# A change to a kernel

A Trainium2 kernel in raw Bass. Each change is traced through the code before it is run; then its result is given, and at the end why.

## The inputs

From the reference program:

~~~python
D_MODEL = 1024
BATCH = 1
SEQ = 256
DEPTH = 2
DEC_BATCH = 8
DEC_SEQ = 4
PAST_LEN = 1024
PAGE_SIZE = 128
N_EVEN = (DEPTH + 1) // 2
N_ODD = DEPTH // 2
D_FF = 2816
EPS = 1e-6
H_A = 8
DH_A = 64
H_IDX = 16
D_IDX = 64
TOPK_MAX = 256
IDX_Q_BLOCK = 64
H_B = 8
DH_B = 64
R_DECAY = 64
R_AAA = 64
R_GATE = 128
D_B_IN = 3 * H_B * DH_B + R_DECAY + R_AAA + R_GATE
LNX_EPS = 64e-5
H_C = 4
DK_C = 64
DV_C = 128
ROPE_BASE = 10000.0
H_D = 4
DK_D = 64
DV_D = 128
CONV_W = 4
CHUNK = 64
D_AB_IN = 3 * H_A * DH_A + H_IDX * D_IDX + D_IDX + H_IDX + D_B_IN
D_AB_OUT = H_A * DH_A + H_B * DH_B
D_CD_IN = 2 * H_C * DK_C + 2 * H_C * DV_C + 2 * H_D * DK_D + 2 * H_D * DV_D + 2 * H_D
D_CD_OUT = H_C * DV_C + H_D * DV_D
kernel_name = 'hybrid_dsa_rwkv7_retnet_mlstm_step'
F32 = jnp.float32
~~~

The reference program's inputs, by name, type and shape:

~~~text
x_prompt: float32 [1, 256, 1024]
x_sample: float32 [8, 4, 1024]
cache_k: float32 [1, 80, 128, 8, 64]
cache_v: float32 [1, 80, 128, 8, 64]
cache_kidx: float32 [1, 80, 128, 64]
state_rwkv: float32 [1, 8, 8, 64, 64]
state_shift: float32 [1, 8, 1792]
state_ret: float32 [1, 8, 4, 64, 128]
state_mlstm_C: float32 [1, 8, 4, 128, 64]
state_mlstm_n: float32 [1, 8, 4, 64]
state_mlstm_m: float32 [1, 8, 4]
state_conv: float32 [1, 8, 3, 512]
page_table: int32 [8, 8]
norm_g: float32 [2, 6, 1024]
ffn_wg: float32 [2, 2, 1024, 2816]
ffn_wu: float32 [2, 2, 1024, 2816]
ffn_wd: float32 [2, 2, 2816, 1024]
ab_w_in: float32 [1, 1024, 4432]
ab_w_out: float32 [1, 1024, 1024]
kidx_g: float32 [1, 64]
rwkv_mu: float32 [1, 1792]
rwkv_w0: float32 [1, 512]
rwkv_w2: float32 [1, 64, 512]
rwkv_a0: float32 [1, 512]
rwkv_a2: float32 [1, 64, 512]
rwkv_g2: float32 [1, 128, 512]
rwkv_kk: float32 [1, 512]
rwkv_ka: float32 [1, 512]
rwkv_rk: float32 [1, 8, 64]
rwkv_lnx_g: float32 [1, 512]
rwkv_lnx_b: float32 [1, 512]
cd_w_in: float32 [1, 1024, 3080]
cd_w_out: float32 [1, 1024, 1024]
ret_gn: float32 [1, 4, 128]
conv_w: float32 [1, 4, 512]
conv_b: float32 [1, 512]
mlstm_if_b: float32 [1, 2, 4]
mlstm_gn: float32 [1, 4, 128]
~~~

## The kernel

This version passes the check below. Parts that the changes do not touch are left out, as marked.

~~~python
from collections import namedtuple
from contextlib import ExitStack
import numpy as np
import concourse.bass as bass
from concourse import mybir
F32 = mybir.dt.float32
I32 = mybir.dt.int32
ALU = mybir.AluOpType
ACT = mybir.ActivationFunctionType
AX_X = mybir.AxisListType.X
P = 128
D_MODEL, D_FF = 1024, 2816
# ... lines 13 to 15 left out
NB, TS = 8, 4
NS = NB * TS
# ... lines 18 to 25 left out
class Chip:
    def __init__(self, nc, ctx, ins, outs):
        self.nc, self.ctx, self.ins, self.outs = nc, ctx, ins, outs
# ... lines 29 to 36 left out
        sb, sem = self.sb, self.sem
# ... lines 38 to 42 left out
        self.xscratch, self.xhi = self.two_types("x_hi", [P, KT, NT])
        self.xscratch2, self.xlo = self.two_types("x_lo", [P, KT, NT])
# ... lines 45 to 50 left out
        self.ring, self.ring_lo = self.two_types("ring", [P, RING, 2, KT, P])
        self.whi = nc.alloc_sbuf_tensor_at("pair_hi", [P, RING, 2, KT, P], F32R, offset=(nc.sbuf_top - size) // 32 * 32)
        self.down, self.down_lo = self.two_types("down", [P, DSLOTS, DK, P])
# ... lines 54 to 83 left out
    def sb(self, name, shape, dt=F32, ctx=None):
        return self.place(name, shape, dt, ctx)[0]
    def in_pair_hi(self, name, shape, slot):
        return self.nc.alloc_sbuf_tensor_at(name, shape, F32, offset=self.below_whi + slot * 2 * KT * P * 4)
    def two_types(self, name, shape, ctx=None):
        wide, offset = self.place(name, shape, F32, ctx)
        return wide, self.nc.alloc_sbuf_tensor_at(name + "_r", shape, F32R, offset=offset)
# ... lines 91 to 97 left out
    def sem(self, name):
        return self.ctx.enter_context(self.nc.semaphore(name))
# ... lines 100 to 190 left out
    def __init__(self, c, name, gain, ctx, scratch=None):
# ... lines 192 to 233 left out
    def __init__(self, c, name, yg, ysq, y2_last, factor, next_gain, ctx, scratch=None):
# ... lines 235 to 372 left out
def ffn_stage(c, f, pre, next_gain, prefetch):
# ... lines 374 to 381 left out
    with ExitStack() as ctx:
        def sb(n, shape, dt=F32):
            return c.sb(f"{n}{f}", shape, dt, ctx=ctx)
        hfree, hhi = c.two_types(f"hidden_hi{f}", [P, FT, NT], ctx)
        hidden, hlo = c.two_types(f"hidden{f}", [P, FT, NT], ctx)
# ... lines 387 to 600 left out
def recurrence(c, z, ymix, ymix_lo, idx, A, par, zlast, shared, pages, small, out):
    nc = c.nc
    S = {}
# ... lines 604 to 608 left out
        S[n] = c.stage_sem(n + "_rk")
    mu = par[:, 0:14]
    w0, a0, kkw, ka, rk, lng, lnb, omka = (par[:, 14 + 4 * j:18 + 4 * j] for j in range(8))
    wa2 = idx.cmask[:, :, :].rearrange("p a n -> p (a n)")
    shiftT = idx.shared_cols[:, 0:14 * NB].rearrange("p (j b) -> p j b", b=NB)
    seg = c.rstd
    spare = idx.wmask[:, :, :].rearrange("p a n -> p (a n)")
# ... lines 616 to 620 left out
    f1, f2, f3 = (shared[:, i * HP * NT:(i + 1) * HP * NT].rearrange("p (h t) -> p h t", h=HP) for i in range(3))
    rows8 = shared[0:8, 3 * HP * NT:3 * HP * NT + NT]
# ... lines 623 to 628 left out
    spare = idx.keys[:, :].rearrange("p b n -> p (b n)")
# ... lines 630 to 645 left out
    B = c.banks
# ... lines 647 to 678 left out
    def mixing(pool):
# ... lines 680 to 692 left out
        d = shared[:, 0:2 * (TP - 1)].rearrange("p (j t) -> p j t", j=2)
# ... lines 694 to 698 left out
        first = shared[:, 0:14].rearrange("p (j a) -> p j a", a=1)
        step(first, zz[:, :, 0:1], rates(0, 14, 1), ALU.mult)
        step(zz[:, :, 0:1], zz[:, :, 0:1], first, ALU.subtract)
        ds = shared[:, 0:14 * NS].rearrange("p (j n) -> p j n", j=14)
        d4 = shared[:, 0:14 * NS].rearrange("p (j b t) -> p j b t", j=14, t=TS)
# ... lines 704 to 709 left out
    def rows_load(sp):
        sp.wait_ge(A["op_sum"], 8)
        sp.dma_start(pair_rows, c.ins["pair_rows"]).then_inc(S["rows_loaded"], 16)
        sp.wait_ge(A["ms_done"], 1)
# ... lines 714 to 733 left out
    def inputs(dve, ln):
# ... lines 735 to 752 left out
        def scaled(slot_of, a):
            for q in range(2):
                for c0, c1, n in ((0, 4, L), (4, 5, NS)):
                    cols = slice(c0 * L, c0 * L + (c1 - c0) * n)
                    last = dve.tensor_tensor(BK[half(q), :, c0:c1, slot_of(q), 0:n],
# ... lines 758 to 1174 left out
            pe.wait_ge(S["yc_sq"], h + 1)
            mm = pe.matmul(B[6][0:8, 0:NT], pair_cols[:, h], f2[:, h], start=(h == 0), stop=(h == HP - 1))
        mm.then_inc(S["i0_sum"], 1)
        for h in range(2, HP):
            pe.wait_ge(S["ss_add"], h - 1)
            sample_state(h)
        def spread(h):
            if h >= 2:
                pe.wait_ge(S["var_used"], h - 1)
            pe.matmul(B[2 + h % 2][:, 0:NT], pair_rows[:, h], rows8, start=True, stop=True).then_inc(S["var_all"], 1)
        pe.wait_ge(S["yc_done"], HP)
        for n in (0, 1):
            for k_ in range(4):
                out.product(pe, n, k_)
        pe.wait_ge(S["inverse_done"], 2)
        for h in range(HP):
            spread(h)
        for n in (2, 3):
            for k_ in range(4):
                out.product(pe, n, k_)
        for k_ in range(4, KT):
            for n in range(4):
                out.product(pe, n, k_)
        pe.wait_ge(S["ss_add"], HP)
    return Recurrence(first_loads=first_loads, lora_loads=lora_loads, zeros=zeros, restricted_keys=restricted_keys, sample_decays=sample_decays, mixing=mixing, last_tokens=last_tokens, rates_taken=rates_taken, rows_load=rows_load, last_loads=last_loads, stores=stores,
                      inputs=inputs, chunks=chunks, decay_inputs=decay_inputs, decays_out=decays_out, rates_out=rates_out, decays_taken=decays_taken, decays=decays, chunks_out=chunks_out,
                      decay_products=decay_products, key_squares=key_squares, rate_products=rate_products, key_norms=key_norms, value_products=value_products,
                      chunk_products=chunk_products)
# ... lines 1203 to 1208 stand in the diff
PAST = 1024
NPG = 8
QW = KS + 8
ROUNDS = (6, 10, 14, 26, 28, 31, 33, 33, 33)
KEYS = PAST + NS
CHUNKS = ((0, 512), (512, 512), (PAST, NS))
SCALE_A = 64 ** -0.5
class IndexKeys:
    def __init__(self, c, ctx):
        self.table = c.sb("table", [1, NB * NPG], I32, ctx=ctx)
        self.keys = c.sb("index_keys", [P, NB, PAST], ctx=ctx)
        self.table_loaded, self.landed = c.stage_sem("table_loaded"), c.stage_sem("index_keys_landed")
        self.par_loaded = c.stage_sem("par_loaded_ds")
        self.kidg = c.sb("kidg", [P, 1], ctx=ctx)
        self.cmask = c.sb("cmask", [P, 2, TP], ctx=ctx)
        self.nmask, self.nmask32 = c.sb("nmask", [P, 9], ctx=ctx), c.sb("nmask32", [NS, NS], ctx=ctx)
# ... lines 1225 to 1231 stand in the diff
            self.numbers[b] = [sp.value_load(self.table[0:1, bass.ds(b * NPG + j, 1)], min_val=0, max_val=c.n_pool - 1) for j in range(NPG)]
def dsa_stage(c, z, vtok, ymix, ymix_lo, idx, pre, joined):
    nc = c.nc
    npairs, stream, first = 16, c.ins["w_ab"], c.pairs
    assert first % RING == 2
    z_done, v_sum, rt_ready, v_done = (
        c.stage_sem(n + "_ab") for n in ("z_done", "v_sum", "rt_ready", "v_done"))
    c.limit = nc.sbuf_top
    S = {n: c.stage_sem(n + "_ds") for n in (
        "ki_sq", "ki_sum", "ki_sd", "ki_done", "wi_done", "qi_done", "qz_zero", "qz_done",
        "ip_sum", "ip_rel", "ip_acc", "is_sum", "is_rel", "is_used", "is_out",
        "tp_max", "tp_rep", "mp_done", "q_moved", "ts_max", "ts_rep", "ms_done",
        "sp_sum", "ri_done", "nb_done", "sp_exp", "pn_done", "pt_sum", "pt_out", "op_sum", "op_out",
        "ks_sum", "ks_out", "mb_sum", "mb_done", "ss_nb", "ss_exp", "ss_norm", "st_sum", "st_out", "pv_sum", "pv_out", "kv_used")}
    kv_landed = [c.stage_sem(f"kv_landed{i}") for i in range(6)]
    S["par_loaded"] = idx.par_loaded
    with ExitStack() as ctx:
        def sb(n, shape, dt=F32):
            return c.sb(n + "_ds", shape, dt, ctx=ctx)
        table, kix = idx.table, idx.keys
        kidg, cmask, nmask, nmask32, esel, wmask, bsel = idx.kidg, idx.cmask, idx.nmask, idx.nmask32, idx.esel, idx.wmask, idx.bsel
        two_pages, rt, par = sb("two_pages", [P, 1024]), sb("rt", [P, 3]), sb("par", [P, 14 + 8 * HP])
# ... lines 1254 to 1265 stand in the diff
        rel4 = spare[:, 0:4 * 512].rearrange("p (u n) -> p u n", u=4)
        rel = rel4[:, 0:3]
        sc = spare[:, 3 * 512:3 * 512 + 2 * KEYS].rearrange("p (g n) -> p g n", g=2)
        kisq, kisd = (spare[:, 3 * 512 + i * NT:3 * 512 + (i + 1) * NT] for i in range(2))
        ip, work = ymix[:, 4:6, 0:TP], z[:, 10:12, 0:TP]
        mp = z[:, 8:10, 0:TP]
        above = ymix[0:NS, 4:8].rearrange("p a t -> p (a t)")[:, 0:KEYS]
        quarters = z[:, 10:16].rearrange("p a t -> p (a t)")
        iq, wq, sq = (quarters[:, i * QW:(i + 1) * QW] for i in range(3))
        moved, pa_, pb_ = (quarters[:, 3 * QW + i * KS:3 * QW + (i + 1) * KS] for i in range(3))
        n_above, n_equal, kth = (sb(n, [NS, 1]) for n in ("n_above", "n_equal", "kth"))
        xflat = c.xscratch[:, :].rearrange("p k t -> p (k t)")
        pa = xflat[:, 0:4 * TP].rearrange("p (a b t) -> p a b t", a=2, b=2)
        pa_flat = xflat[:, 0:4 * TP].rearrange("p (g n) -> p g n", g=2)
        pt = xflat[:, 4 * TP:8 * TP].rearrange("p (a b t) -> p a b t", a=2, b=2)
        mx, nb_, rs, ri = (sb(n, [P, 2, 2]) for n in ("mx", "nb", "rs", "ri"))
        mxs, nbs, rss, ris = (sb(n, [P, 2]) for n in ("mxs", "nbs", "rss", "ris"))
        pts = c.xscratch2[:, :].rearrange("p k t -> p (k t)")[:, 0:9 * 2 * P].rearrange("p (g j r) -> p g j r", g=2, j=9)
        ring_kv = c.ring[:, :].rearrange("p (s u) a k m -> p s (u a k m)", s=2)
        kix_kv = kix[:, :].rearrange("p (s b) n -> p s (b n)", s=2)
        slots = [ring_kv[:, 0], ring_kv[:, 1], kix_kv[:, 0], kix_kv[:, 1]]
        after_sc = 3 * 512 + 2 * KEYS
        PIECES = (0, 512, 1024, after_sc, after_sc + 512, after_sc + 1024)
# ... lines 1289 to 1297 stand in the diff
            if slot == 5:
                return eight_pages[:, j]
            return two_pages[:, (j - 6) * 512:(j - 5) * 512] if j >= 6 else spare[:, PIECES[j]:PIECES[j] + 512]
        B = c.banks
        q, k, qz_src, ki = z[:, 0:4], z[:, 4:8], z[:, 8:16], z[:, 30]
        def half(u):
            return slice(u * 64, u * 64 + 64)
        def quarter(s):
            return slice(s * NS, s * NS + NS)
        def sync(sp):
            def load(src, b, slot, js=range(NPG), signal=None):
                for j in js:
                    sp.dma_start(page_of(slot, j),
                                 c.ins[src][bass.ds(idx.numbers[b][j], 1)].rearrange("a p n -> (a p) n")).then_inc(kv_landed[slot if signal is None else signal], 16)
            def load_halves(src, b, slots_of, used):
                for u in range(2):
                    sp.wait_ge(S["kv_used"], used - 1 + u)
                    for e in range(2):
                        load(src, b + e, slots_of[b + e], range(4 * u, 4 * u + 4), 4 + u)
            send_pair_loop(c, sp, stream, RING, 3)
            send_pairs(c, sp, stream, 16, 2)
            for dst, src in ((idx.kidg[:, :], "kidg"), (idx.cmask[:, :, :], "cmask"), (idx.nmask[:, :], "nmask"), (idx.nmask32[:, :], "nmask32"),
                             (idx.esel[:, :], "esel"), (idx.wmask[:, :, :], "wmask"), (idx.bsel[:, :, :], "bsel")):
                sp.dma_start(dst, c.ins[src]).then_inc(idx.par_loaded, 16)
            sp.wait_ge(idx.table_loaded, 16)
            idx.read_numbers(sp, c, 0, 1, 2, 3)
            sp.wait_ge(c.pair_done, first + npairs)
            load("cache_k", 0, KEY_SLOTS[0])
            load("cache_v", 1, VALUE_SLOTS[1])
            idx.read_numbers(sp, c, 4, 5)
            for u in range(4):
                sp.wait_ge(S["is_sum"], 3 * u + 2)
                load("cache_k", 2 + u // 2, KEY_SLOTS[2 + u // 2], range(4 * (u % 2), 4 * (u % 2) + 4))
            sp.wait_ge(S["is_used"], 12)
            sp.wait_ge(c.pair_done, first + npairs + 2)
            load("cache_k", 1, KEY_SLOTS[1])
            load("cache_v", 0, VALUE_SLOTS[0])
            idx.read_numbers(sp, c, 6)
            idx.read_numbers(sp, c, 7)
            sp.wait_ge(v_done, 3)
            c.store(sp, c.outs["v_p"], vtok[:, 0:2])
            c.store(sp, c.outs["v_s"], vtok[0:NS, 2])
            c.store(sp, c.outs["k"], z[:, 4:8])
# ... lines 1341 to 1347 stand in the diff
                    load("cache_v", b, VALUE_SLOTS[b], range(4 * u, 4 * u + 4))
            rk.rows_load(sp)
            load_halves("cache_v", 6, VALUE_SLOTS, 10)
            sp.wait_ge(c.stored, 48)
            sp.wait_ge(S["ki_done"], 1)
            c.store(sp, c.outs["kidx"], ki[0:64])
            rk.last_loads(sp)
            rk.stores(sp)
            stores_done(c, sp)
        def gpsimd(pool):
            pool.wait_ge(z_done, 1)
            pool.memset(qi[:, :, :, :, :], 0.0).then_inc(S["qz_zero"], 1)
            pool.wait_ge(c.pair_done, first + npairs + 2)
            pool.wait_ge(S["qz_zero"], 1)
            pool.memset(qz[:, :, :, :], 0.0).then_inc(S["qz_zero"], 1)
            rk.first_loads(pool)
            pool.wait_ge(S["is_out"], 2)
            for s in range(4):
                pool.dma_start(iss[:, s * KS:(s + 1) * KS], iq[quarter(s), 0:KS]).then_inc(S["q_moved"], 16)
                pool.dma_start(iss[:, PAST + s * 8:PAST + s * 8 + 8], iq[quarter(s), KS:QW]).then_inc(S["q_moved"], 16)
            rk.mixing(pool)
            rk.zeros(pool)
            rk.restricted_keys(pool)
            rk.sample_decays(pool)
        def tensor(pe):
            def values_in(i, ks):
                project_values(c, pe, first + npairs, lambda i, mm: mm.then_inc(*((v_sum, 1) if i < 2 else (c.pair_done, 2))), (i,), ks)
            def index_scores(i):
# ... lines 1376 to 1404 left out
            def weigh(n):
                g, ch = n // 3, n % 3
                c0, w = CHUNKS[ch]
                pe.wait_ge(S["is_rel"], n + 1)
                if ch < 2:
                    for e in range(2):
                        mm = pe.matmul(B[5][quarter(2 * ch + e), 0:KS], wsel[:, g], rel[:, n % 3, e * KS:(e + 1) * KS],
# ... lines 1412 to 1418 left out
            for n in range(12):
                g, ch = n // 3, n % 3
                c0, w = CHUNKS[ch]
                if ch == 0:
                    pe.wait_ge(idx.landed, 16 * NB * NPG)
                if n >= 3:
                    pe.wait_ge(S["is_rel"], n - 2)
                for e in range(2):
                    b = 2 * g + e
                    rhs = kix[:, b, c0:c0 + w] if ch < 2 else ki[:, TP:NT]
                    mm = pe.matmul(B[2 + n % 3][64 * e:64 * e + 64, 0:w], qi[:, b].rearrange("p a h t -> p (a h t)"), rhs, start=True, stop=True)
                mm.then_inc(S["is_sum"], 1)
                if n >= 1:
                    weigh(n - 1)
            weigh(11)
            values_in(2, range(KT))
            def probs_out(h):
                pe.wait_ge(S["pn_done"], h + 1)
                if h >= 2:
                    pe.wait_ge(S["pt_out"], h - 1)
                for kt in range(2):
                    for t in range(2):
                        mm = pe.transpose(B[2 + h % 2][:, kt * TP + t * P:kt * TP + t * P + P], pa[:, h % 2, t, kt * P:kt * P + P], c.ident[:, :])
                mm.then_inc(S["pt_sum"], 1)
            def values(h):
                hp, p_ = h // 2, h % 2
                pe.wait_ge(S["pt_out"], h + 1)
                if h == 0:
                    pe.wait_ge(S["is_rel"], 12)
                if p_ == 0 and hp >= 1:
                    pe.wait_ge(S["op_out"], hp)
                for kt in range(2):
                    mm = pe.matmul(B[4][half(p_), 0:TP], vtok[:, kt, h * 64:h * 64 + 64], pt[:, h % 2, kt], start=(kt == 0), stop=(kt == 1))
                mm.then_inc(S["op_sum"], 1)
            def key_scores(g):
                if g == 0:
                    pe.wait_ge(S["qz_done"], 1)
                    pe.wait_ge(S["is_out"], 2)
                else:
# ... lines 1458 to 1465 stand in the diff
                            rhs = kb[:, 4 * ch:4 * ch + 4, h] if ch < 2 else k[:, h, TP:NT]
                            mm = pe.matmul(B[5 + ch][32 * (b % 4):32 * (b % 4) + 32, 0:w], qz[:, b, h], rhs, start=(h == 0), stop=(h == HP - 1))
                    if ch < 2:
                        mm.then_inc(S["kv_used"], 2)
                mm.then_inc(S["ks_sum"], 4)
            for h in range(8):
                if h == 0:
                    pe.wait_ge(S["mp_done"], 1)
                if h >= 2:
                    pe.wait_ge(S["sp_exp"], h - 1)
                out = [B[h % 2][:, t * TP:(t + 1) * TP] for t in range(2)]
                for t in range(2):
                    pe.matmul(out[t], q[half(h % 2), h // 2, t * P:(t + 1) * P], k[half(h % 2), h // 2, 0:TP], start=(t == 0), stop=False, skip_group_check=True)
                for t in range(2):
                    mm = pe.matmul(out[t], c.ident[:, :], mp[:, t], start=False, stop=True, skip_group_check=True)
                mm.then_inc(S["sp_sum"], 1)
                if h == 7:
                    key_scores(1)
                if h >= 1:
                    probs_out(h - 1)
                if h >= 2:
                    values(h - 2)
                if h == 2:
                    key_scores(0)
            probs_out(7)
            values(6)
            values(7)
            rk.decay_products(pe)
            pe.wait_ge(S["ms_done"], 1)
            pe.wait_ge(S["ks_out"], 6)
            for n in range(6):
                g, ch = n // 3, n % 3
# ... lines 1498 to 1504 stand in the diff
                for m in range(3):
                    n = 3 * g + m
                    if n >= 3:
                        pe.wait_ge(S["st_out"], n - 2)
                    for j in range(4 * m, min(4 * m + 4, 9)):
                        w = P if j < 8 else NS
                        mm = pe.transpose(B[m][0:w, (j - 4 * m) * P:(j - 4 * m + 1) * P], sc[:, g, j * P:j * P + w], c.ident[:, :])
                    mm.then_inc(S["st_sum"], 1)
            def heads_transposed(g):
                pe.wait_ge(S["pv_out"], g + 1)
                for h in range(HP):
                    mm = pe.transpose(B[6 * g][:, h * P:h * P + P], pa_flat[:, g, h * P:h * P + P], c.ident[:, :])
                mm.then_inc(S["pv_sum"], 1)
            def sample_values(seqs, js):
                g = seqs[0] // 4
                for j in js:
                    for b in seqs:
                        cols = slice(32 * (b % 4), 32 * (b % 4) + 32)
                        if j < NPG:
                            mm = pe.matmul(B[5 + g][cols, :], pts[:, g, j, cols], page_of(VALUE_SLOTS[b], j), start=(j == 0), stop=False)
                        else:
                            mm = pe.matmul(B[5 + g][cols, :], pts[0:NS, g, 8, cols], vtok[0:NS, 2, :], start=False, stop=True)
# ... lines 1527 to 1533 stand in the diff
            pe.wait_ge(v_done, 3)
            pages_landed(range(4))
            sample_values(range(4), range(4)).then_inc(S["kv_used"], 1)
            rk.rate_products(pe)
            weights_transposed(1)
            sample_values(range(4), range(4, 6))
            pe.wait_ge(S["st_out"], 5)
            rk.key_squares(pe)
            sample_values(range(4), range(6, NPG + 1)).then_inc(S["kv_used"], 2)
            pe.wait_ge(S["st_out"], 6)
            rk.rates_taken(pe)
            pages_landed((4, 5))
# ... lines 1546 to 1552 stand in the diff
            heads_transposed(1)
            rk.chunk_products(pe)
        def pt_out(act, h):
            act.wait_ge(S["pt_sum"], h + 1)
            if h >= 2:
                act.wait_ge(S["op_sum"], h - 1)
            act.activation(pt[:, h % 2], B[2 + h % 2][:, :].rearrange("p (k n) -> p k n", k=2), ACT.Copy).then_inc(S["pt_out"], 1)
        def scalar(act):
            pre.act_sd(act, B[6])
            act.wait_ge(z_done, 1)
            act.dma_start(idx.table[:, :], c.ins["table"]).then_inc(idx.table_loaded, 16)
            act.wait_ge(idx.table_loaded, 16)
            with act.Fori(0, NB) as b:
                for j in range(NPG):
                    page = act.value_load(idx.table[0:1, bass.ds(b * NPG + j, 1)], min_val=0, max_val=c.n_pool - 1)
                    act.dma_start(idx.keys[:, bass.ds(b, 1), j * P:(j + 1) * P].rearrange("p a n -> p (a n)"),
                                  c.ins["cache_i"][bass.ds(page, 1)].rearrange("a p n -> (a p) n")).then_inc(idx.landed, 16)
            def value_rows(i):
                n = TOK[i][1]
                if i < 2:
                    act.wait_ge(v_sum, i + 2)
                else:
                    act.wait_ge(c.pair_done, first + npairs + 2)
                act.activation(vtok[0:n, i], B[4 + i][0:n, :], ACT.Copy, scale=rt[0:n, i:i + 1]).then_inc(v_done, 1)
            act.wait_ge(z_done, npairs)
            act.activation(kisq[:, :], ki, ACT.Square).then_inc(S["ki_sq"], 1)
            act.wait_ge(v_sum, 1)
            for i, (t0, n) in enumerate(TOK):
# ... lines 1581 to 1600 left out
            def keys_out(g):
                for ch, (c0, w) in enumerate(CHUNKS):
                    act.wait_ge(S["ks_sum"], 4 * g + 4)
                    act.activation(sc[:, g, c0:c0 + w], B[5 + ch][:, 0:w], ACT.Copy).then_inc(S["ks_out"], 1)
# ... lines 1605 to 1624 left out
            rk.decay_inputs(act)
            rk.decays_out(act)
            for g in range(2):
                act.wait_ge(S["ss_nb"], g + 1)
                act.activation(sc[:, g], sc[:, g], ACT.Exp, scale=SCALE_A, bias=nbs[:, g:g + 1], accum_out=rss[:, g:g + 1]).then_inc(S["ss_exp"], 1)
            def weights_out(g):
                for m in range(3):
                    act.wait_ge(S["st_sum"], 3 * g + m + 1)
                    if m < 2:
                        act.activation(pts[:, g, 4 * m:4 * m + 4], B[m][:, :].rearrange("p (j r) -> p j r", j=4), ACT.Copy).then_inc(S["st_out"], 1)
                    else:
                        act.activation(pts[0:NS, g, 8], B[m][0:NS, 0:P], ACT.Copy).then_inc(S["st_out"], 1)
            def values_out(g):
                act.wait_ge(S["kv_used"], NB + 2 * g + 3)
                act.activation(pa_flat[:, g], B[5 + g][:, :], ACT.Copy).then_inc(S["pv_out"], 1)
            weights_out(0)
            rk.rates_out(act)
            weights_out(1)
            rk.decays(act)
            values_out(0)
            values_out(1)
            rk.chunks_out(act)
        def vector(dve):
            def ln(ins):
                c.link(dve, "dve", ins)
            project_dve(c, dve, z, z_done, npairs, npairs + 2, first, pre)
            dve.wait_ge(S["par_loaded"], 112)
            dve.wait_ge(S["ki_sd"], 1)
# ... lines 1653 to 1658 stand in the diff
            dve.wait_ge(S["qz_zero"], 1)
            for p_ in range(2):
                last = dve.tensor_copy(qi[half(p_), :, p_], qz_src[half(p_), :, TP:NT].rearrange("p h (b t) -> p b h t", t=TS))
            last.then_inc(S["qi_done"], 1)
            ln(dve.tensor_copy(ip[:, :, :], cmask[:, :, :]))
            n = 0
            for i in range(8):
                dve.wait_ge(S["ip_rel"], 2 * i + 2)
                for e in range(2):
                    for t in range(2):
                        h = 2 * (2 * (i // 2) + e) + (i + t) % 2
                        if n >= 2:
                            dve.wait_ge(S["ip_acc"], n - 1)
                        dve.scalar_tensor_tensor(ip[:, t], rel4[:, (2 * i + t) % 4, e * TP:(e + 1) * TP], wip[:, t * 16 + h:t * 16 + h + 1], ip[:, t],
                                                 ALU.mult, ALU.add).then_inc(S["ip_acc"], 1)
                        n += 1
            dve.wait_ge(S["ip_acc"], 32)
            ln(dve.tensor_copy(work[:, :, :], ip[:, :, :]))
            n = 0
            for i in range(KP // 8):
                for t in range(2):
                    if i:
                        dve.wait_ge(S["tp_rep"], n - 1)
                    dve.max(t8[:, t], work[:, t]).then_inc(S["tp_max"], 1)
                    n += 1
                for t in range(2):
                    dve.wait_ge(S["tp_max"], n - 1 + t)
                    dve.match_replace(out=work[:, t], in_to_replace=t8[:, t], in_values=work[:, t], imm_value=TAKEN).then_inc(S["tp_rep"], 1)
            dve.wait_ge(S["tp_rep"], n)
            ln(dve.tensor_scalar(work[:, :, :], work[:, :, :], -2.0e38, NEG, ALU.is_gt, ALU.mult))
# ... lines 1689 to 1706 left out
            def out(hp):
                dve.wait_ge(S["op_sum"], 2 * hp + 2)
                dve.tensor_copy(ymix[:, hp, 0:TP], B[4][:, 0:TP]).then_inc(S["op_out"], 1)
# ... lines 1710 to 1723 left out
                dve.wait_ge(S["ts_max"], QW // 8)
                dve.tensor_copy(moved[quarter(0)], sq[quarter(1), 8:QW])
                ln(dve.tensor_copy(moved[quarter(2)], sq[quarter(3), 8:QW]))
                dve.scalar_tensor_tensor(pa_[quarter(0)], moved[quarter(0)], -1.0, sq[quarter(0), 0:KS], ALU.mult, ALU.max)
                ln(dve.scalar_tensor_tensor(pa_[quarter(2)], sq[quarter(2), 0:KS], -1.0, moved[quarter(2)], ALU.mult, ALU.min))
                a, b = pa_, pb_
                d = KS // 2
                while d >= 1:
                    av, bv = (x.rearrange("p (m e d) -> p m e d", e=2, d=d) for x in (a, b))
                    dve.tensor_tensor(bv[0:96, :, 0], av[0:96, :, 0], av[0:96, :, 1], ALU.max)
                    last = dve.tensor_tensor(bv[0:96, :, 1], av[0:96, :, 0], av[0:96, :, 1], ALU.min)
                    if d == 1:
                        last.then_inc(S["ts_max"], 1)
                    else:
                        ln(last)
                    a, b = b, a
                    d //= 2
            def threshold():
                dve.wait_ge(S["ts_max"], QW // 8 + 1)
                ln(dve.tensor_copy(moved[quarter(0)], pa_[quarter(2)]))
                dve.wait_ge(S["q_moved"], 128)
                ln(dve.scalar_tensor_tensor(pb_[quarter(0)], moved[quarter(0)], -1.0, pa_[quarter(0)], ALU.mult, ALU.max))
                ln(dve.tensor_reduce(kth[:, :], pb_[quarter(0)], AX_X, ALU.min))
                ln(dve.tensor_scalar(above, iss[:, :], kth[:, 0:1], None, ALU.is_gt))
                dve.tensor_reduce(n_above[:, :], above, AX_X, ALU.add)
                ln(dve.tensor_scalar(iss[:, :], iss[:, :], kth[:, 0:1], None, ALU.is_equal))
            def select():
                dve.tensor_scalar(n_equal[:, :], n_above[:, :], -1.0, float(KS), ALU.mult, ALU.add)
# ... lines 1752 to 1759 stand in the diff
            for h in range(8):
                if h == 7:
                    threshold()
                head(h)
                for i in range(ROUNDS[h], ROUNDS[h + 1]):
                    top_eight(i)
                    if i == ROUNDS[h] + 1:
# ... lines 1767 to 1777 stand in the diff
                    n = 3 * g + ch
                    dve.wait_ge(S["ks_out"], n + 1)
                    dve.wait_ge(S["mb_sum"], n + 1)
                    dve.tensor_tensor(sc[:, g, c0:c0 + w], sc[:, g, c0:c0 + w], B[6 + n % 2][:, 0:w], ALU.add).then_inc(S["mb_done"], 1)
            def largest(g):
                dve.wait_ge(S["mb_done"], 3 * g + 3)
                ln(dve.tensor_reduce(mxs[:, g:g + 1], sc[:, g], AX_X, ALU.max))
                dve.tensor_scalar(nbs[:, g:g + 1], mxs[:, g:g + 1], -SCALE_A, None, ALU.mult).then_inc(S["ss_nb"], 1)
            def divided(g):
                dve.wait_ge(S["ss_exp"], g + 1)
                ln(dve.reciprocal(ris[:, g:g + 1], rss[:, g:g + 1]))
                dve.tensor_scalar(sc[:, g], sc[:, g], ris[:, g:g + 1], None, ALU.mult).then_inc(S["ss_norm"], 1)
            masked(0)
            masked(1)
            largest(0)
            largest(1)
            divided(0)
            divided(1)
            rk.inputs(dve, ln)
            for g in range(2):
                dve.wait_ge(S["pv_sum"], g + 1)
                for h in range(8):
                    src = B[6 * g][half(h % 2), (h // 2) * P:(h // 2) * P + P].rearrange("p (b h t) -> p b h t", b=4, h=8)
                    last = dve.tensor_copy(ymix[half(h % 2), h // 2, TP + 16 * g:TP + 16 * g + 16].rearrange("p (b t) -> p b t", t=TS), src[:, :, h])
            last.then_inc(joined.ymix_made, 1)
            rk.chunks(dve, ln)
    c.pairs += npairs + 2
    return Stage(sync, tensor, scalar, vector, gpsimd)
# ... lines 1806 to 1808 left out
class CdParams:
    def __init__(self, c, ctx):
        def sb(n, shape, src=None):
            t = c.sb(n + "_cm", shape, ctx=ctx)
            self.loads.append((t, src or n))
            return t
# ... lines 1815 to 1832 left out
    def load(self, c, eng):
        for t, src in self.loads:
            eng.dma_start(t[:], c.ins[src]).then_inc(self.loaded, 16)
def cd_stage(c, z, vtok, ymix, ymix_lo, params, pre, out):
# ... lines 1837 to 1843 left out
    S = {n: c.sem(n + "_cm") for n in (
        "n_loaded", "rs_loaded", "c_loaded", "rot_sum", "rope_done", "qdec_done", "ext_pad", "conv_out", "conv_done", "silu_done",
        "gate_x", "gate_ln", "gate_arg", "gate_exp", "s_sum", "s_out", "kt_sum", "kt_out", "y_sum", "y_out", "rp_sum", "rp_out",
        "vb_done", "rn_sum", "rn_out", "gut_sum", "m_sum", "e_arg", "e_exp", "qk_sum", "a_done", "emj_sum", "emj_out", "sq_sum", "qsc_done",
        "wt_sum", "c_kept", "kd_sum", "kd_out", "num_sum", "h_done", "cp_sum", "cp_out", "kb_done", "cn_sum", "cn_out", "n_sum", "n_out",
        "mean_sum", "yc_done", "yc_sq", "var_sum", "var_sd", "var_rows", "var_all", "var_used", "gates_done", "padded")}
    with ExitStack() as ctx:
        def sb(n, shape, dt=F32):
            return c.sb(n + "_cm", shape, dt, ctx=ctx)
# ... lines 1853 to 1858 left out
        c0 = c.in_pair_hi("c0_cm", [P, NB, 4, 64], 0)[:, :, :, :]
# ... lines 1860 to 1896 left out
        B = c.banks
# ... lines 1898 to 1905 left out
        def sync(sp):
# ... lines 1907 to 1922 left out
            sp.dma_start(c0, c.ins["c0"]).then_inc(S["c_loaded"], 16)
# ... lines 1924 to 1943 left out
            sp.dma_start(c.outs["C_s"], c0).then_inc(states_stored, 16)
# ... lines 1945 to 1955 left out
        def vector(dve):
            def ln(ins):
                c.link(dve, "dve", ins)
# ... lines 1959 to 2135 left out
            def sample_state(h, bank):
                dve.wait_ge(S["cn_sum"], h + 1)
                dve.tensor_tensor(c0[:, :, h], c0[:, :, h], B[bank][:, :].rearrange("p (b d) -> p b d", b=NB), ALU.add).then_inc(S["cn_out"], 1)
# ... lines 2139 to 2158 left out
        def scalar(act):
# ... lines 2160 to 2168 left out
            params.load(c, act)
# ... lines 2170 to 2221 left out
            for h in range(4):
                for b in range(NB):
                    act.activation(c0[:, b, h], c0[:, b, h], ACT.Copy, scale=carp[:, h, b:b + 1]).then_inc(S["c_kept"], 1)
# ... lines 2225 to 2524 left out
def program(nc, ins, outs):
    with ExitStack() as ctx:
# ... lines 2527 to 2544 left out
        with ExitStack() as mixer:
            z = c.sb("z", [P, 32, NT], ctx=mixer)
            vtok = c.sb("vtok", [P, 3, 512], ctx=mixer)
            ymix, ymix_lo = c.two_types("ymix", [P, KT, NT], mixer)
            with ExitStack() as attention:
                idx = IndexKeys(c, attention)
                joined = JoinedOut(c, "ab_out", c.pairs + 18, ymix_lo, (7, 0, 1, 6, 4, 5, 4, 5))
                together(nc, start, ffn0, dsa_stage(c, z, vtok, ymix, ymix_lo, idx, pre, joined))
# ... lines 2553 to 2557 left out
        with ExitStack() as mixer:
            z = c.sb("z2", [P, 16, NT], ctx=mixer)
            vtok = c.sb("vtok2", [P, 6, 512], ctx=mixer)
            ymix, ymix_lo = c.two_types("ymix2", [P, KT, NT], mixer)
# ... lines 2562 to 2578 left out
def lay_out_rwkv(m, i):
# ... lines 2580 to 2582 left out
    cols = np.concatenate([q, k, qi, zb, ki, ki, wi, np.zeros((D_MODEL, 112), np.float32)], 1)
    wv = v.reshape(KT, P, 2048 // 4).transpose(1, 0, 2).reshape(P, 2, 2048).transpose(1, 0, 2)
    m["w_ab"] = np.concatenate([pairs(columns(cols)), wv])
    m["rk_par"] = np.ascontiguousarray(np.concatenate([half_major(i["rwkv_mu"][0], 14)] + [
        half_major(i[n][0].reshape(512), HP) for n in ("rwkv_w0", "rwkv_a0", "rwkv_kk", "rwkv_ka", "rwkv_rk", "rwkv_lnx_g", "rwkv_lnx_b")], 1))
    m["wa2"] = np.concatenate([i["rwkv_w2"][0], i["rwkv_a2"][0]])
    m["g2"] = i["rwkv_g2"][0]
    m["shiftT"] = feature_major(i["state_shift"][0])
    s = i["state_rwkv"][0].reshape(NB, HP, 2, L, L)
    m["s0t"] = np.ascontiguousarray(s.transpose(2, 4, 0, 1, 3).reshape(P, NB, HP, L))
    seg = np.ones(NT, np.float32)
    seg[0:TP:L] = 0
    seg[TP::TS] = 0
    m["seg"] = np.tile(seg, (P, 1))
    s_, t = np.arange(L)[:, None], np.arange(L)[None]
    same = (s_ < NS) & (t < NS) & (s_ // TS == t // TS)
    g = [np.concatenate([(s_ < t) & x, (s_ <= t) & x], 1) for x in (np.ones((L, L), bool), same)]
    m["gmask"] = np.tile(np.stack(g, 1), (2, 1, 1)).astype(np.float32)
    m["amask"] = np.tile(np.stack([(t < s_), (t < s_) & same], 1), (2, 1, 1)).astype(np.float32)
    m["bmask"] = np.tile((s_ < NS) & (s_ // TS == np.arange(NB)[None]), (2, 1)).astype(np.float32)
    m["id2"] = np.tile(np.eye(L, dtype=np.float32), (2, 1))
def lay_out_dsa(m, i):
    m["table"] = i["page_table"].reshape(1, NB * NPG)
    kc = i["cache_k"][0].reshape(-1, P, HP, P)
    m["cache_k"] = np.ascontiguousarray(kc.transpose(0, 3, 2, 1).reshape(-1, P, 512))
    m["cache_v"] = i["cache_v"][0].reshape(-1, P, 512)
    m["cache_i"] = np.ascontiguousarray(np.tile(i["cache_kidx"][0].transpose(0, 2, 1), (1, 2, 1)))
    m["kidg"] = np.tile(i["kidx_g"][0].reshape(64, 1), (2, 1))
# ... lines 2611 to 2617 stand in the diff
    m["esel"] = (np.arange(16)[:, None] == 2 * hp + par).astype(np.float32)
    col = np.arange(NS)
    m["wmask"] = np.stack([(col[None] == ((2 * g + b2) * TS + tt)[:, None]) / 32 for g in range(4)], 1).astype(np.float32)
    m["bsel"] = np.stack([(col[:, None] == ((4 * g + row // 32) * TS + row % 4)[None]) for g in range(2)], 1).astype(np.float32)
def lay_out_cd(m, i):
    w = i["cd_w_in"][0]
    qc, kc, vc, gc, qkd, vd, ig, fg, og = np.split(w, np.cumsum([256, 256, 512, 512, 512, 512, 4, 4]), axis=1)
    pad = np.zeros((D_MODEL, P - 4), np.float32)
    def values(v):
        return v.reshape(KT, P, 512).transpose(1, 0, 2).reshape(P, 2, 2048).transpose(1, 0, 2)
    m["w_cd"] = np.concatenate([pairs(columns(np.concatenate([qc, kc, gc, qkd, og], 1))), values(vc), values(vd)])
    m["w_gates"] = np.ascontiguousarray(columns(np.concatenate([ig, pad[:, 0:28], fg, pad[:, 0:92]], 1))[0])
    m["w_ab_out"] = pairs(columns(i["ab_w_out"][0]))
    m["w_cd_out"] = pairs(columns(i["cd_w_out"][0]))
    gamma = 1.0 - np.exp2(-5.0 - np.arange(4))
    lg = np.log1p(-np.exp2(-5.0 - np.arange(4, dtype=np.float64)))
    par, hrow = np.arange(P) // 64, np.arange(4)
    g4 = np.exp(TS * lg[2 * np.arange(2)[None] + par[:, None]]).astype(np.float32)
    taps = np.concatenate([i["conv_w"][0].reshape(4, 4, P).transpose(2, 1, 0), i["conv_b"][0].reshape(4, P).T[:, :, None]], 2)
    m["cd_par"] = np.ascontiguousarray(np.concatenate([i["ret_gn"][0].T, i["mlstm_gn"][0].T, taps.reshape(P, 20), g4], 1))
    m["ifb"] = np.ascontiguousarray(i["mlstm_if_b"][0].T)
    pos = np.concatenate([np.arange(TP), np.tile(PAST + np.arange(TS), NB)]).astype(np.float32)
    inv = (np.float32(10000.0) ** (-np.arange(32, dtype=np.float32) / np.float32(32))).astype(np.float32)
    ang = (pos[None] * inv[np.arange(P) % 32][:, None]).astype(np.float32).astype(np.float64)
    m["cs"] = np.stack([np.cos(ang), np.sin(ang)], 1).astype(np.float32)
    r = np.zeros((P, P), np.float32)
    for o in range(P):
        r[o + 32 if o % 64 < 32 else o - 32, o] = -1 if o % 64 < 32 else 1
    m["rot"] = r
    s, j = np.arange(P)[:, None, None], np.arange(TP)[None, None]
    m["dmask"] = np.where(j >= s, np.exp(np.maximum(j - s, 0) * lg[None, :, None]) / 8, 0).astype(np.float32)
    s, j = np.arange(NS)[:, None, None], np.arange(NS)[None, None]
    m["dms"] = np.where((j >= s) & (j // TS == s // TS), np.exp(np.maximum(j - s, 0) * lg[None, :, None]) / 8, 0).astype(np.float32)
    m["gq"] = np.exp((np.arange(NS) % TS + 1)[None, None] * lg[2 * np.arange(2)[None] + par[:, None]][:, :, None]).astype(np.float32)
    last = np.concatenate([TP - 1 - np.arange(TP), np.tile(TS - 1 - np.arange(TS), P // TS)]).reshape(3, P).T
    m["wS"] = (np.exp(last[:, :, None] * lg[None, None]) / 8).astype(np.float32)
    s, j = np.arange(P)[:, None], np.arange(TP)[None]
    m["lmask"] = np.where(j >= s, 0, NEG).astype(np.float32)
    s, j = np.arange(NS)[:, None], np.arange(NS)[None]
    m["lms"] = np.where((j >= s) & (j // TS == s // TS), 0, NEG).astype(np.float32)
    m["sel"] = np.tile(np.eye(P, 4, dtype=np.float32)[:, :, None], (1, 1, P))
    m["selq"] = (hrow[:, None, None] == (2 * np.arange(2)[:, None] + par[None])[None]).astype(np.float32)
    seg = np.ones(NT, np.float32)
    seg[0] = 0
    seg[TP::TS] = 0
    m["rows"] = np.tile(np.stack([seg, np.where(seg == 0, NEG, 0).astype(np.float32)]), (4, 1, 1)).astype(np.float32)
    m["m0"] = np.concatenate([np.zeros((4, 1), np.float32), i["state_mlstm_m"][0].T], 1)
    m["bm"] = (np.arange(NS)[:, None] // TS == np.arange(NB)[None]).astype(np.float32)
# ... lines 2666 to 2670 left out
    m["c0"] = np.ascontiguousarray(C.transpose(2, 0, 1, 3))
    m["c0t"] = np.ascontiguousarray(C.reshape(NB, 2, 2, P, 64).transpose(2, 4, 0, 1, 3).reshape(P, NB, 2, P))
def lay_out(i):
# ... lines 2674 to 2677 left out
    m["ident"] = np.eye(P, dtype=np.float32)
    m["ones"] = np.ones((P, P), np.float32)
    m["half_ones"] = np.kron(np.eye(2, dtype=np.float32), np.ones((64, 64), np.float32))
    q = np.arange(P) // 64
    pair = (np.arange(8)[:, None, None] == 2 * np.arange(4)[:, None] + q[None]).astype(np.float32)
    m["pair_rows"], m["pair_cols"] = pair, np.ascontiguousarray(pair.transpose(2, 1, 0))
    m["head_rows"] = np.tile(np.eye(P, 8, dtype=np.float32)[:, :, None], (1, 1, P))
    m["head_cols"] = np.tile(np.eye(8, dtype=np.float32)[None], (P, 1, 1))
    m["eps"] = np.tile(np.array([EPS, 4 * EPS, 1e-5, 64e-5], np.float32), (P, 1))
# ... lines 2687 to 2714 left out
    return tuple(np.ascontiguousarray(a) for a in out)
def kernel(**inputs):
# ... lines 2717 to 2723 left out
    outs = {name: nc.dram_tensor(f"out_{name}", shape, _mybir.dt.float32, kind="ExternalOutput").ap()
# ... lines 2725 to 2728 left out
~~~

## The check

Each version is built for the chip and then run in the instruction-level simulator with its race detector on. The run must end, and the outputs must be finite and agree with the reference within bounds. A version can fail by a data race, a semaphore race, a deadlock, NaN or inf, wrong values, a read of memory that it has not written, or a refusal by the build. The simulator fills memory that was never written with NaN and refuses most reads of bytes that still belong to an earlier tile. The race detector takes semaphore waits and drains, with what follows from them, as order. Queue order serves between TensorE's matmuls and transposes, except in the row-tile case below; on another engine it does not order a compute instruction's write after an earlier compute instruction's read, whatever the distance. It also counts as data races, when nothing orders them, two engines on one PSUM bank and 32-partition quadrant, reads included; two matmuls from different row tiles of one tiling mode into one bank and quadrant; and two Pool instructions in which different Q7 cores both read or both write the same 16 partitions, the cores being counted from each operand's start partition. A wait on an engine's compute instruction covers its earlier compute instructions. Most reads of SBUF or PSUM bytes last written under another tensor's name are refused, padding included.

## Change 1, to the kernel above

~~~diff
--- before.py
+++ after.py
@@ -1203,6 +1203,7 @@
 GROUPS = (((0, 8), (8, 16), (16, 20)), ((0, 8), (8, 16)))
 N_POWERS = 1 + len(GROUPS[0]) + 4 * len(GROUPS[1])
 NEG = -1.0e30
+MASKED = -2.0 ** 99
 TAKEN = -3.0e38
 KP = 64
 KS = 256
@@ -1225,7 +1226,7 @@
         self.shared_cols = c.sb("esel", [P, P], ctx=ctx)
         self.esel = self.shared_cols[0:16, :]
         self.wmask = c.sb("wmask", [P, 4, NS], ctx=ctx)
-        self.bsel = c.sb("bsel", [NS, 2, P], ctx=ctx)
+        self.bsel, self.bsel_r = c.two_types("bsel", [NS, 2, P], ctx)
         self.numbers = {}
     def read_numbers(self, sp, c, *sequences):
         for b in sequences:
@@ -1254,12 +1255,13 @@
         assert c.top <= c.below_whi
         c.top = c.below_whi
         eight_pages = sb("eight_pages", [P, NPG, 512])
-        shared = sb("shared", [P, 160 + 1536 + 16 + 2 * KEYS])
+        shared, shared_r = c.two_types("shared_ds", [P, 160 + 1536 + 16 + 2 * KEYS], ctx)
         early = ymix[:, 0:4].rearrange("p a t -> p (a t)")
         wip, wsel = early[:, 0:32], early[:, 32:160].rearrange("p (g n) -> p g n", g=4)
         qi = early[:, 160:672].rearrange("p (b a h t) -> p b a h t", b=NB, a=2, h=8)
         t8 = early[:, 672:688].rearrange("p (t n) -> p t n", t=2)
         qz = shared[:, 672:1696].rearrange("p (b h n) -> p b h n", b=NB, h=HP)
+        iss_r = shared_r[0:NS, 1712:1712 + KEYS]
         iss, rank = (shared[0:NS, 1712 + i * KEYS:1712 + (i + 1) * KEYS] for i in range(2))
         zlast = sb("zlast", [P, 14, 1 + NB])
         spare = c.down[:, :].rearrange("p s k m -> p (s k m)")
@@ -1289,9 +1291,9 @@
         assert PIECES[5] + 512 <= 2 * FT * P
         rk = recurrence(c, z, ymix, ymix_lo, idx, S, par, zlast, shared, eight_pages, two_pages, joined)
         KEY_SLOTS = (0, 1, 2, 3, 0, 1, 2, 3)
-        KEY_LOADS = (1, 1, 1, 1, 2, 2, 2, 2)
+        KEY_LOADS = (2, 2, 2, 2, 3, 3, 3, 3)
         VALUE_SLOTS = (4, 5, 0, 1, 2, 3, 4, 5)
-        VALUE_LOADS = (1, 1, 3, 3, 3, 3, 2, 2)
+        VALUE_LOADS = (2, 6, 5, 5, 5, 5)
         def page_of(slot, j):
             if slot < 4:
                 return slots[slot][:, j * 512:(j + 1) * 512]
@@ -1341,7 +1343,7 @@
             for u in range(2):
                 sp.wait_ge(S["kv_used"], 2 + 2 * u)
                 for b in range(4, 8):
-                    load("cache_k", b, KEY_SLOTS[b], range(4 * u, 4 * u + 4))
+                    load("cache_k", b, KEY_SLOTS[b], range(4 * u, 4 * u + 4), (KEY_SLOTS[b], 5)[u])
             for u in range(2):
                 sp.wait_ge(S["kv_used"], 6 + 2 * u)
                 for b in range(2, 6):
@@ -1458,8 +1460,10 @@
                     pe.wait_ge(S["ks_out"], 3)
                 four = range(4 * g, 4 * g + 4)
                 for b in four:
-                    pe.wait_ge(kv_landed[KEY_SLOTS[b]], 128 * KEY_LOADS[b])
+                    pe.wait_ge(kv_landed[KEY_SLOTS[b]], 64 * KEY_LOADS[b])
                 for ch, (c0, w) in enumerate(CHUNKS):
+                    if g == 1 and ch == 1:
+                        pe.wait_ge(kv_landed[5], 64 * VALUE_LOADS[1])
                     for h in range(HP):
                         for b in four:
                             kb = slots[KEY_SLOTS[b]].rearrange("p (j h n) -> p j h n", j=NPG, h=HP)
@@ -1498,7 +1502,7 @@
                 c0, w = CHUNKS[ch]
                 if n >= 2:
                     pe.wait_ge(S["mb_done"], n - 1)
-                pe.matmul(B[6 + n % 2][:, 0:w], bsel[:, g], iss[:, c0:c0 + w], start=True, stop=True).then_inc(S["mb_sum"], 1)
+                pe.matmul(B[6 + n % 2][:, 0:w], idx.bsel_r[:, g], iss_r[:, c0:c0 + w], start=True, stop=True).then_inc(S["mb_sum"], 1)
             pe.wait_ge(S["pt_out"], 8)
             def weights_transposed(g):
                 pe.wait_ge(S["ss_norm"], g + 1)
@@ -1527,7 +1531,7 @@
                 return mm
             def pages_landed(seqs):
                 for b in seqs:
-                    pe.wait_ge(kv_landed[VALUE_SLOTS[b]], 128 * VALUE_LOADS[b])
+                    pe.wait_ge(kv_landed[VALUE_SLOTS[b]], 64 * VALUE_LOADS[b])
             rk.decays_taken(pe)
             weights_transposed(0)
             pe.wait_ge(S["st_out"], 3)
@@ -1546,7 +1550,7 @@
             rk.key_norms(pe)
             pe.wait_ge(kv_landed[4], 256)
             sample_values(range(4, 8), range(4))
-            pe.wait_ge(kv_landed[5], 256)
+            pe.wait_ge(kv_landed[5], 512)
             sample_values(range(4, 8), range(4, NPG + 1)).then_inc(S["kv_used"], 2)
             rk.value_products(pe)
             heads_transposed(0)
@@ -1653,6 +1657,7 @@
             ln(dve.reciprocal(kisd[:, :], kisd[:, :]))
             dve.scalar_tensor_tensor(ki, ki, kidg[:, 0:1], kisd[:, :], ALU.mult, ALU.mult).then_inc(S["ki_done"], 1)
             dve.wait_ge(S["ki_sum"], 2)
+            dve.tensor_copy(idx.bsel_r[:, :, :], bsel[:, :, :])
             dve.tensor_scalar(wip[:, :], B[1][:, 0:32], 1.0 / 32, None, ALU.mult)
             dve.tensor_tensor(wsel[:, :, :], wmask[:, :, :], B[1][:, 32:64].rearrange("p (a n) -> p a n", a=1).to_broadcast([P, 4, NS]),
                               ALU.mult).then_inc(S["wi_done"], 1)
@@ -1752,8 +1757,8 @@
                 ln(dve.tensor_tensor_scan(rank[:, :], c.ones[0:NS, 0:1].to_broadcast([NS, KEYS]), iss[:, :], 0.0, ALU.mult, ALU.add))
                 ln(dve.scalar_tensor_tensor(rank[:, :], rank[:, :], n_equal[:, 0:1], iss[:, :], ALU.is_le, ALU.mult))
                 ln(dve.tensor_tensor(rank[:, :], rank[:, :], above, ALU.add))
-                ln(dve.tensor_scalar(iss[:, :], rank[:, :], -NEG, NEG, ALU.mult, ALU.add))
-                dve.tensor_tensor(iss[:, PAST:KEYS], iss[:, PAST:KEYS], nmask32[:, :], ALU.add).then_inc(S["ms_done"], 1)
+                ln(dve.tensor_scalar(iss_r[:, :], rank[:, :], -MASKED, MASKED, ALU.mult, ALU.add))
+                dve.tensor_tensor(iss_r[:, PAST:KEYS], iss[:, PAST:KEYS], nmask32[:, :], ALU.add).then_inc(S["ms_done"], 1)
             for i in range(ROUNDS[0]):
                 top_eight(i)
             sample_queries()
@@ -1767,11 +1772,12 @@
                         norm(h)
                 if ROUNDS[h] == ROUNDS[h + 1]:
                     norm(h)
-                if h >= 3 and h % 2:
+                if h in (3, 5):
                     out((h - 3) // 2)
                 if h == 5:
                     merge_quarters()
             select()
+            out(2)
             out(3)
             def masked(g):
                 for ch, (c0, w) in enumerate(CHUNKS):
@@ -2611,7 +2617,7 @@
     t, s = np.arange(TP)[:, None], np.arange(TP)[None]
     m["cmask"] = np.ascontiguousarray(np.where(s <= t, 0, NEG).astype(np.float32).reshape(2, P, TP).transpose(1, 0, 2))
     t, s = np.arange(NS)[:, None], np.arange(NS)[None]
-    m["nmask32"] = np.where((s <= t) & (s // TS == t // TS), 0, NEG).astype(np.float32)
+    m["nmask32"] = np.where((s <= t) & (s // TS == t // TS), 0, MASKED).astype(np.float32)
     m["nmask"] = np.concatenate([m["nmask32"].reshape(NS, 4, 8).transpose(1, 0, 2).reshape(P, 8), 1.0 - 2.0 * (np.arange(P)[:, None] // NS % 2)], 1).astype(np.float32)
     row = np.arange(P)
     b2, par, hp, tt = row // 64, row // 32 % 2, row // 4 % 8, row % 4
~~~

### Trace

**Step 1. The hunks in order.**
1. New constant `MASKED = -2.0 ** 99`.
2. `bsel` becomes a `two_types` pair: `bsel` (F32) and `bsel_r` (F32R) at one offset.
3. `shared` becomes the pair `shared_ds` / `shared_ds_r`. `iss_r = shared_r[0:NS, 1712:1712 + KEYS]` lies on exactly the bytes of `iss`.
4. `KEY_LOADS` and `VALUE_LOADS` are restated in units of 64.
5. The second half of `cache_k` 4 to 7 signals `kv_landed[5]`.
6. `key_scores` waits 64 * KEY_LOADS, and for g == 1, ch == 1 also waits on `kv_landed[5]`.
7. The mask matmul into B[6], B[7] reads `bsel_r` and `iss_r`.
8. `pages_landed` uses units of 64, and the last wait on `kv_landed[5]` becomes 512.
9. DVE copies `bsel` into `bsel_r`.
10. `select` writes `iss_r` with MASKED.
11. `out(2)` moves behind `select()`.
12. Host `nmask32` (and through it `nmask`) uses MASKED.

**Step 2. Constants.** Does the reduced format spoil the mask? `rank` is 0 or 1, so `rank * 2^99 - 2^99` is 0 or -2^99, and the addition of `nmask32` gives 0, -2^99 or -2^100. All are powers of two or zero, with no mantissa to lose. The selector is 0 or 1, so the products are exact. The sums stay near 1e30, and `SCALE_A` times that is finite. `nmask` going from -1e30 to about -6.3e29 still sits far below any score and above TAKEN = -3e38. Values hold.

**Step 3. The `bsel` pair.** The DMA writes `bsel`. DVE has waited on `par_loaded` 112, which is seven loads of 16, before `dve.tensor_copy(idx.bsel_r[:, :, :], bsel[:, :, :])`. That instruction reads under the name `bsel`, whose DMA wrote it last, and writes under `bsel_r`. PE reads `bsel_r` after `pe.wait_ge(S["ms_done"], 1)`, a DVE increment that comes much later and covers the copy. No later read of `bsel` under the old name is printed. Both matmul operands are F32R with 32 partitions, 128 stationary columns and at most 512 moving columns, and the output is one bank. The size is still 2 * 128 * 4 bytes per partition.

**Step 4. Key semaphores.** One page load gives 16, so a sequence of eight gives 128.
- Slots 0 to 3, first load: 128 = 64 * 2. The g = 0 wait matches.
- After `kv_used` >= 2, pages 0 to 3 of sequences 4 to 7 add 64 each on their own slot: 192 = 64 * 3. The g = 1 wait matches.
- After `kv_used` >= 4, pages 4 to 7 of four sequences add 4 * 64 = 256 to `kv_landed[5]`. Together with the 128 of `cache_v` 1 this makes 384 = 64 * 6 = 64 * VALUE_LOADS[1].

Chunk 0 reads `kb[:, 0:4]`, pages 0 to 3, and chunk 1 reads pages 4 to 7 behind the 384 wait. Could value loads fill slot counts early? They need `kv_used` >= 6, which comes from g = 1 chunk 0, after the 192 waits. Pages 4 to 7 of those slots wait for 8, the end of chunk 1. Each count is therefore the full total when awaited.

**Step 5. Value semaphores.** Sequence 0 in slot 4: 128 = 64 * 2. Sequence 1 in slot 5: 384. Sequences 2 to 5 in slots 0 to 3: 192 + 128 = 320 = 64 * 5. `load_halves` for sequences 6 and 7 adds 2 * 64 to `kv_landed[4]`, giving 256, and 2 * 64 to `kv_landed[5]`, giving 512. Its first half starts at `kv_used` 9, posted after `pages_landed(range(4))` has passed 384. `VALUE_LOADS` is shorter, but only indices up to 5 are used. The counts agree.

**Step 6. `out(2)` moved.** Does this make a cycle? `values(6)` waits `op_out` >= 3, which `out(2)` now gives after `select()`. `out(2)` needs `op_sum` 6, from `values(5)`, which PE issues in its h = 7 trip, ahead of `values(6)`. PE's `probs_out(7)` also stands before `values(6)`, and DVE's normalisation of head 7 does not need `values(6)`. The printed `select` lines wait on no PE result from `values(6)`. `pt_out(7)` on ScalarE needs `op_sum` >= 6 and `pt_sum` >= 8, the latter from `probs_out(7)`. `above` covers `ymix` tiles 4 to 7, while `out(2)` writes tile 2. The B[4] overwrite stays behind `op_out`. No cycle appears.

**Step 7. `iss_r` in `select`.** The two instructions are:
`ln(dve.tensor_scalar(iss_r[:, :], rank[:, :], -MASKED, MASKED, ALU.mult, ALU.add))`
`dve.tensor_tensor(iss_r[:, PAST:KEYS], iss[:, PAST:KEYS], nmask32[:, :], ALU.add)`

The first writes columns 1712 to 2767 of partitions 0 to 31 through the tensor `shared_ds_r`. `ln` orders the second behind it, so the timing is closed. Under which name does the second read? Its first input is `iss`, a slice of `shared`, the tensor `shared_ds`. Columns PAST to KEYS are 1024 to 1055 of the view, or columns 2736 to 2767 of the buffer: 128 bytes per partition on 32 partitions.

Does anything write those bytes under `shared_ds` in between? The two instructions are adjacent in `select`, and `ln` separates them by a wait only. The pool DMAs into `iss` came before `threshold`, which waited on `q_moved` 128. The recurrence's use of `shared` comes later. Last writer: `shared_ds_r`. Reader: `shared_ds`. `two_types` makes the second by `alloc_sbuf_tensor_at(name + "_r", ...)`, so it is a separate named tensor. The check refuses most reads of bytes last written under another tensor's name, and equal offset does not help.

**Step 8. Other cross-name reads.** The mask matmul reads `iss_r`, last written as `iss_r`: consistent. `rank` and `above` keep their own names. Later temporaries in `shared`, such as `f1` to `f3`, have their first writes in omitted lines and are not judged.

**Step 9. Weighing.** Semaphore arithmetic, constants, the PE operands and the moved `out(2)` all close. One fault remains: the `iss[:, PAST:KEYS]` input in `select`. It does not depend on the schedule and comes before `ms_done`, hence before any mask matmul. The forecast is a refused read of bytes owned by the other name. The remaining doubt is whether the refusal applies between the two views of one `two_types` pair.

Verdict before the run: it reads memory that it has not written, or goes out of bounds (chance of passing: 10 in 100).

### Result

The version read memory that it had not written, or went out of bounds.

~~~text
RuntimeError: Attempt to read data for sbuf tensor shared_ds_101 (id: 58) accessed memory that's potentially conflicting with
  - shared_ds_r_102 (line 90, 
~~~

## Trying a fix

Step 7 found this fault: `shared_ds_101` is the F32 tensor read as `iss[:, PAST:KEYS]`, and `shared_ds_r_102` its F32R twin, written just before through `iss_r`. The message is cut after `line 90`. A repair must read the twin; `bsel` shows no such slip.

~~~diff
--- before.py
+++ after.py
@@ -1759,5 +1759,5 @@
                 ln(dve.tensor_tensor(rank[:, :], rank[:, :], above, ALU.add))
                 ln(dve.tensor_scalar(iss_r[:, :], rank[:, :], -MASKED, MASKED, ALU.mult, ALU.add))
-                dve.tensor_tensor(iss_r[:, PAST:KEYS], iss[:, PAST:KEYS], nmask32[:, :], ALU.add).then_inc(S["ms_done"], 1)
+                dve.tensor_tensor(iss_r[:, PAST:KEYS], iss_r[:, PAST:KEYS], nmask32[:, :], ALU.add).then_inc(S["ms_done"], 1)
             for i in range(ROUNDS[0]):
                 top_eight(i)
~~~

The input now carries the name that wrote columns 1024 to 1055, and `ln` still orders the add behind that write. Zero and -2^99 survive F32R unchanged, so the sum keeps its value, and no semaphore count or space total moves. What remains is a fault the refusal hid: a later reuse of `shared` in the left-out recurrence, the F32R matmul, or the new key and value waits. The printed counts close, so a pass is likely. Chance of passing: 85 in 100.

The patched version passed the check.

The run confirms that the add may read `iss_r` and that no second fault that this check can find hid behind the refusal, though the patched version was not run on a chip. The patch only quiets the check: address, values and order stay the same, and nothing is given up. "A repair must read the twin" is too strong: both writes could go to `iss`, with a later copy into `iss_r`.

## Why change 1 failed

The deciding rule stands in the check: most reads of bytes last written under another tensor's name are refused, here even where both tensors lie at one offset. Before the change, the scale in `select` wrote `iss` and the add read and wrote `iss`, one name throughout.

`ln` already ordered the write before the read, both views have 4-byte elements, and the values at stake, 0 and -2^99, need no mantissa bits. From the code, only the checker objects; a chip run is not shown.

The trace in hindsight. The forecast was right, by the right cause. Step 7 decided it, and its finding on the two names holds. Its sentence "The recurrence's use of `shared` comes later" is too broad: `rk.mixing(pool)` takes scratch such as `d = shared[:, 0:2 * (TP - 1)]` right after the moves into `iss` in the Pool's program, and the printed code shows nothing that holds it until after `select`. The printed scratch of `mixing` ends below column 512, well clear of `iss` at column 1712, so the finding is not affected. The semaphore totals of steps 4 and 5 recount as stated: 128, 192, 384, 320, 256 and 512. The result settles the doubt of step 9: the refusal does apply between the two views of one `two_types` pair. The patched version passed with the `bsel` pair, the new waits and the moved `out(2)` in place, though no run tested any of them alone. Step 6 relied partly on left-out lines for the instructions around `norm`, and step 8 left the later temporaries in `shared` open.

To carry over. When a change adds a second typed tensor at the same offset and redirects a write to it, list every later read of those bytes and check that each goes through the name last written, including an in-place update whose output was renamed but whose input was not.
